# A change to a kernel

A Trainium2 kernel in raw Bass. Each change is traced through the code before it is run; then its result is given, and at the end why.

## The inputs

From the reference program:

~~~python
D_MODEL = 1024
BATCH = 1
SEQ = 1024
DEPTH = 1
ATTN_Q_HEADS = 8
ATTN_KV_HEADS = 2
HEAD_DIM = 64
ATTN_WIDTH = ATTN_Q_HEADS * HEAD_DIM
KV_WIDTH = ATTN_KV_HEADS * HEAD_DIM
WINDOW = 128
ATTN_BLOCK = 128
N_REL_BUCKETS = 32
REL_MAX_DISTANCE = 128
SSM_HEADS = 8
SSM_HEAD_DIM = 64
SSM_WIDTH = SSM_HEADS * SSM_HEAD_DIM
SSM_STATE = 128
SSM_GROUPS = 2
SSM_BC = SSM_GROUPS * SSM_STATE
SSM_CONV = 4
SSM_CHUNK = 256
MIX_WIDTH = ATTN_WIDTH + SSM_WIDTH
IN_SPLITS = (ATTN_WIDTH, KV_WIDTH, KV_WIDTH, SSM_WIDTH, SSM_WIDTH, SSM_BC, SSM_BC, SSM_HEADS)
IN_PROJ_WIDTH = sum(IN_SPLITS)
D_FF = 2816
FFN_CONV = 3
NORM_EPS = 1e-6
N_MOD = 6
kernel_name = "hymba_swa_sink_ssd_convffn_adaln"
_drawn_inputs = setup_inputs
def setup_inputs(seed: int = 0) -> dict:
    key = jax.random.key(seed)
    ks = iter(jax.random.split(key, 32))
    f32 = jnp.float32
    nrm = lambda shape, scale: jax.random.normal(next(ks), shape, f32) * scale
    gain = lambda shape: 1.0 + nrm(shape, 0.05)
    x = nrm((BATCH, SEQ, D_MODEL), 1.0)
    c = nrm((BATCH, D_MODEL), 1.0)
    rel_bias = nrm((N_REL_BUCKETS, ATTN_Q_HEADS), 0.5)
    w_ada = nrm((DEPTH, D_MODEL, N_MOD * D_MODEL), D_MODEL ** -0.5)
    b_ada = nrm((DEPTH, N_MOD * D_MODEL), 0.02)
    pre_mix_w = gain((DEPTH, D_MODEL))
    w_in = nrm((DEPTH, D_MODEL, IN_PROJ_WIDTH), D_MODEL ** -0.5)
    attn_sinks = nrm((DEPTH, ATTN_Q_HEADS), 0.5)
    ssm_conv_w = nrm((DEPTH, SSM_CONV, SSM_WIDTH + 2 * SSM_BC), SSM_CONV ** -0.5)
    ssm_conv_b = nrm((DEPTH, SSM_WIDTH + 2 * SSM_BC), 0.02)
    dt0 = jnp.exp(jax.random.uniform(next(ks), (DEPTH, SSM_HEADS), f32,
                                     math.log(1e-3), math.log(1e-1)))
    ssm_dt_bias = dt0 + jnp.log(-jnp.expm1(-dt0))
    ssm_a_log = jnp.log(jax.random.uniform(next(ks), (DEPTH, SSM_HEADS), f32, 1.0, 16.0))
    ssm_d = gain((DEPTH, SSM_HEADS))
    ssm_norm_w = gain((DEPTH, SSM_WIDTH))
    w_out = nrm((DEPTH, MIX_WIDTH, D_MODEL), MIX_WIDTH ** -0.5)
    post_mix_w = gain((DEPTH, D_MODEL))
    pre_ffn_w = gain((DEPTH, D_MODEL))
    w_up = nrm((DEPTH, D_MODEL, 2 * D_FF), D_MODEL ** -0.5)
    ffn_conv_w = nrm((DEPTH, FFN_CONV, 2 * D_FF), FFN_CONV ** -0.5)
    ffn_conv_b = nrm((DEPTH, 2 * D_FF), 0.02)
    w_down = nrm((DEPTH, D_FF, D_MODEL), D_FF ** -0.5)
    post_ffn_w = gain((DEPTH, D_MODEL))
    return {"x": x, "c": c, "rel_bias": rel_bias, "w_ada": w_ada, "b_ada": b_ada,
            "pre_mix_w": pre_mix_w, "w_in": w_in, "attn_sinks": attn_sinks,
            "ssm_conv_w": ssm_conv_w, "ssm_conv_b": ssm_conv_b, "ssm_dt_bias": ssm_dt_bias,
            "ssm_a_log": ssm_a_log, "ssm_d": ssm_d, "ssm_norm_w": ssm_norm_w,
            "w_out": w_out, "post_mix_w": post_mix_w, "pre_ffn_w": pre_ffn_w,
            "w_up": w_up, "ffn_conv_w": ffn_conv_w, "ffn_conv_b": ffn_conv_b,
            "w_down": w_down, "post_ffn_w": post_ffn_w}
def setup_inputs(seed=0):
    import zlib
    import numpy as np
    out = dict(_drawn_inputs(seed))
    spreads = {}
    factors = {'attn_sinks': 8.0,
     'ssm_conv_b': 6.025,
     'ssm_d': 7.838,
     'ssm_norm_w': 2.685,
     'ffn_conv_b': 5.793}
    for name, (base, spread) in spreads.items():
        noise = np.random.default_rng([zlib.crc32(name.encode()), seed]).standard_normal(out[name].shape)
        drawn = base * np.exp(spread * noise) if base else spread * noise
        out[name] = __import__('jax').numpy.asarray(drawn.astype(out[name].dtype))
    for name, factor in factors.items():
        out[name] = (out[name] * factor).astype(out[name].dtype)
    return out
~~~

## The kernel

This version passes the check below. Parts that the changes do not touch are left out, as marked.

~~~python
import math
from contextlib import ExitStack
import numpy as np
import concourse.bass as bass
from concourse import mybir
D = 1024
T = 1024
P = 128
KT = D // P
NB = T // P
H = 8
HD = 64
NPAIR = H // 2
GROUPS = 2
FF = 2816
FT = FF // P
NBUCKET = 32
EXT = 3 * P
EPS = 1e-6
NEG = -1e30
U_IN, U_DT, U_OUT = 0, 14, 19
PRODUCTS = 7
# ... lines 23 to 29 stand in the diff
SLOT = [14, 15, 16, 17, 18, 19, 20, 21, 0, 1, 2, 3, 8, 9, None, 4, 5, 6, 7]
# ... lines 31 to 37 left out
N_SMALL, N_LATE = 10, 10
N_CONV_ROWS = 40
N_FFN_ROWS = 88
N_MOD_ROWS = 64
# ... lines 42 to 44 left out
    squares = np.concatenate([
        np.eye(P), i[:, None] <= i[None, :], i[:, None] > i[None, :], np.eye(P)[::-1]], axis=1)
# ... lines 47 to 57 left out
def hybrid_layer_kernel(nc, x, c, rel_bias, w_ada, b_ada, pre_mix_w, w_in, attn_sinks, ssm_conv_w,
# ... lines 59 to 66 left out
    x2, out2 = x[0], out[0]
    w_in2, w_out2, w_up2, w_down2, w_ada2 = w_in[0], w_out[0], w_up[0], w_down[0], w_ada[0]
    bias_d = nc.dram_tensor("bias_by_distance", (H, EXT), f32).ap()
    x1_d = nc.dram_tensor("residual_after_mixer", (T, D), f32).ap()
    f_d = nc.dram_tensor("ffn_hidden", (FF, T), f32).ap()
    t_d = nc.dram_tensor("down_weight_sums", (FF, D), f32).ap()
    ctx = ExitStack()
    with ctx:
        def sb(name, shape, dt=f32):
            return ctx.enter_context(nc.sbuf_tensor(name, shape, dt))
        def sem(name):
            return ctx.enter_context(nc.semaphore(name))
        with nc.sbuf_tensor("big", [P, FT, T], f32) as big:
# ... lines 80 to 85 left out
        with nc.sbuf_tensor("spare", [P, 2 * KT, T], f32) as spare:
            pass
        a_hi = sb("a_hi", [P, KT, T], f32r)
        a_lo = sb("a_lo", [P, KT, T], f32r)
        raw = sb("raw", [P, 2, T])
        w_hi = sb("w_hi", [P, 2, T], f32r)
        w_lo = sb("w_lo", [P, 2, T], f32r)
        with nc.sbuf_tensor("scratch", [P, 4 * T], f32) as scratch:
# ... lines 94 to 96 left out
        gate_rows = sb("gate_rows", [P, 2, D])
        sq = sb("sq", [P, 3 * P])
        ones = sb("ones", [P, P])
        cols = sb("cols", [P, 280])
        modc = sb("modc", [P, 32])
        ca = sb("ca", [P, 2, KT])
# ... lines 103 to 106 left out
        ident, upper, strict = sq[:, 0:P], sq[:, P:2 * P], sq[:, 2 * P:3 * P]
# ... lines 108 to 110 left out
        def bank(b, n=1):
            return ps[:, b * 512:(b + n) * 512]
        def ring(t, u):
            return t[:, u % 2, :]
        def flat(tiles):
# ... lines 116 to 125 stand in the diff
            return big[:, SLOT[n], i * P:(i + w) * P]
# ... lines 127 to 148 left out
        rows = scratch[:, 2048:2560].rearrange("p (t n) -> p t n", t=4)
        post_bc = big[:, 20:22, :]
        x_sq = big[:, 12, :]
        hot_sb = scratch[0:NBUCKET + 1, 2560:2560 + EXT]
        rb_sb = scratch[0:NBUCKET + 1, 2944:2944 + H]
# ... lines 154 to 158 left out
        t1_sum = scratch[:, 2048:4096].rearrange("p (k t) -> p k t", k=4)
# ... lines 160 to 177 left out
        EARLY, MIDDLE, LATE = (0, 256), (256, 384), (384, 512)
        REST = (256, 512)
        PARTS = (EARLY, MIDDLE, LATE)
        TOKEN_SPLITS = [("b11", 0), ("b11", 1), ("b21", 0), ("b21", 1), ("t1", EARLY), ("t2", EARLY), ("t4", EARLY),
# ... lines 182 to 187 stand in the diff
        def token_part(ap, part):
            return ap[:, 2 * part:2 * part + 2, :] if isinstance(part, int) else ap[:, :, part[0]:part[1]]
# ... lines 190 to 208 left out
        def f_tile(k):
            return big[:, F_PLACE[k], :]
# ... lines 211 to 243 left out
        def x1T_bank(b):
# ... lines 245 to 254 stand in the diff
        s_x1l = sem("x1_reloaded")
        s_out = [sem(f"out_stored{i}") for i in range(2)]
        s_pool, s_pc = sem("pool_constants"), sem("pool_chain")
        s_cs = sem("silu_c_ready")
        s_sq, s_rs = sem("x_squares_summed"), sem("x_rstd_ready")
        s_xn, s_xT, s_xe = sem("xn_ready"), sem("xn_transposed"), sem("xnT_evacuated")
        s_acc = sem("ada_chunk_summed")
        s_rT, s_cols = sem("vector_rows_transposed"), sem("columns_ready")
        s_mp, s_mod = sem("mod_sums_in_psum"), sem("mod_ready")
        s_h, s_hA = sem("h_even_tiles_modulated"), sem("h_odd_tiles_modulated")
        s_hhi, s_hlo = sem("h_hi_ready"), sem("h_lo_ready")
        s_whi, s_wlo, s_wu = sem("w_hi_ready"), sem("w_lo_ready"), sem("w_unit_used")
        s_evA, s_evD = sem("psum_freed_by_act"), sem("psum_freed_by_dve")
        s_c0, s_th, s_si = sem("conv_first_tap"), sem("tanh_done"), sem("silu_done")
        s_ext, s_exs = sem("bias_vectors_in_psum"), sem("bias_vectors_ready")
# ... lines 270 to 289 left out
        s_q2, s_r2, s_n2 = sem("x1_squares"), sem("x1_rstd"), sem("x1_normalised")
# ... lines 291 to 298 stand in the diff
        s_uh, s_ul = sem("up_weights_hi"), sem("up_weights_lo")
        s_up, s_cp, s_ad = sem("up_product_done"), sem("up_product_copied"), sem("up_block_assembled")
# ... lines 301 to 308 stand in the diff
        s_dc, s_da = sem("down_product_copied"), sem("down_block_assembled")
# ... lines 310 to 313 left out
        def loaded(u):
            return 16 * (u // 2 + 1 + min(2, u // 2 + 1) - (u > U_DT and u % 2 == U_DT % 2)
                         - 2 * (u >= U_OUT + 6))
# ... lines 317 to 340 stand in the diff
            sp.dma_start(rows[0:32, 1, :], ssm_conv_w[0].rearrange("t (m n) -> (t m) n", n=P)).then_inc(s_small, 16)
            sp.dma_start(rows[32:40, 1, :], ssm_conv_b[0].rearrange("(r n) -> r n", n=P)).then_inc(s_small, 16)
            fw = ffn_conv_w[0].rearrange("t (m n) -> (t m) n", n=P)
            sp.dma_start(rows[0:88, 2, :], fw[0:88, :]).then_inc(s_small, 16)
            sp.dma_start(rows[0:44, 3, :], fw[88:132, :]).then_inc(s_small, 16)
            sp.dma_start(rows[44:88, 3, :], ffn_conv_b[0].rearrange("(r n) -> r n", n=P)).then_inc(s_small, 16)
# ... lines 347 to 358 stand in the diff
                                 (hv[:, EA, :], ssm_a_log), (hv[:, DD, :], ssm_d), (normw[:, :], ssm_norm_w),
                                 (gate_rows[:, 0, :], b_ada[:, 2 * D:3 * D]),
                                 (gate_rows[:, 1, :], b_ada[:, 5 * D:6 * D]),
                                 (post_bc[:, 0, :], post_mix_w), (post_bc[:, 1, :], post_ffn_w)]:
# ... lines 363 to 389 stand in the diff
                for chunk_no in {2: [6], 3: [7], 4: [8], 5: [9, 10], 6: [11]}.get(n, []):
                    load_chunk(chunk_no)
            def load_xr(b):
                sp.dma_start(xr[:, b % 2, :], x2[b * P:(b + 1) * P, :]).then_inc(s_xr[b % 2], 16)
            def load_out(k, done):
                sp.dma_start(w_out_at(k), w_out2[k * P:(k + 1) * P, :]).then_inc(done, 16)
            for k in range(2):
                sp.wait_ge(s_wlo, U_OUT + k - 1)
# ... lines 398 to 404 stand in the diff
            sp.wait_ge(s_wlo, U_OUT + 4)
            load_xr(0)
            load_xr(1)
            def load_pair(p, par):
                for half in range(2):
                    dst = raw_pair(par)[:, half * T:(half + 1) * T].rearrange("p (k n) -> p k n", k=KT)
# ... lines 411 to 415 left out
            sp.wait_ge(s_wlo, U_OUT + KT)
            load_pair(0, 0)
            for b in range(NB):
                sp.wait_ge(s_mx, b + 1)
                sp.dma_start(x1_d[b * P:(b + 1) * P, :], xr[:, b % 2, :]).then_inc(s_x1[b % 2], 16)
                if b + 2 < NB:
# ... lines 422 to 428 stand in the diff
                if not isinstance(k, int) or k > 0:
# ... lines 430 to 453 left out
            def load_rhs(s):
                j, k = divmod(s, KH)
                table, high, half = {J1: (w_down2, 0, 0), J2: (w_down2, 1, 0), J5: (t_d, 0, 0), J6: (t_d, 1, 1),
                                     J3: (w_down2, 1, 1), J7: (t_d, 0, 1), J4: (t_d, 1, 0)}[j]
                row = (high * KH + k) * P
# ... lines 459 to 469 stand in the diff
            sp.wait_ge(s_ul, 4 * (FT - 2) + 4)
            for s in range(DOWN_RING):
# ... lines 472 to 513 left out
        def _(pool):
# ... lines 515 to 518 left out
            def link(ins):
                chain[0] += 1
                ins.then_inc(s_pc, 1)
                pool.wait_ge(s_pc, chain[0])
            def rstd(dst, src, width, done):
                link(pool.tensor_scalar(src, src, 1.0 / width, EPS, ALU.mult, ALU.add))
                power = minus_half if src.shape[1] == 1 else minus_half.to_broadcast(list(src.shape))
                pool.tensor_tensor(dst, src, power, ALU.pow).then_inc(done, 1)
            def x_rstd(b):
# ... lines 528 to 540 stand in the diff
# ... lines 541 to 590 left out
            for b in range(NB):
                pool.wait_ge(s_dq, b + 1 + (4 if b < 4 else 8))
                link(pool.tensor_tensor(st[:, 88 + b:89 + b], st[:, 88 + b:89 + b], st[:, 96 + b:97 + b], ALU.add))
# ... lines 594 to 608 stand in the diff
            def x_evacuate(b):
                act.wait_ge(s_xT, b + 1)
                act.activation(xnT[:, :, b * P:(b + 1) * P],
                               bank(2 * (b % 3), 2).rearrange("p (k t) -> p k t", k=KT), ACT.Copy).then_inc(s_xe, 1)
            def split_hi(u, du=0):
                slot = u % 2
                act.wait_ge(s_w[slot], du * 8 + loaded(u))
                if u >= 2:
                    act.wait_ge(s_wu, du + (u - 1))
# ... lines 618 to 649 stand in the diff
                    m = CONV.index(n)
                    act.activation(proj(n), src, ACT.Identity, scale=cols[:, C_CONV + 24 + m:C_CONV + 25 + m],
                                   bias=cols[:, C_CONV + 32 + m:C_CONV + 33 + m]).then_inc(s_c0, 1)
# ... lines 653 to 681 left out
            def probs_evacuate(u):
# ... lines 683 to 685 left out
                src = bank(6).rearrange("p (e k q) -> p e k q", e=2, k=2)
                dst = probT[:, (u % 2) * 512:(u % 2 + 1) * 512].rearrange("p (e k q) -> p e k q", e=2, k=2)
                k0 = 1 if u < NPAIR else 0
                act.activation(dst[:, :, k0:, :], src[:, :, k0:, :], ACT.Copy).then_inc(s_pe, 1)
# ... lines 690 to 696 stand in the diff
                    .then_inc(s_bias, 1)
            for n in range(1, U_OUT):
                if n + 1 == U_DT:
                    act.wait_ge(s_late, 16 * N_LATE)
                    act.wait_ge(s_wu, n)
# ... lines 702 to 729 left out
# ... lines 730 to 736 stand in the diff
                    act.wait_ge(s_wu, U_OUT)
                act.activation(a_hi[:, k, :], w_out_at(k), ACT.Copy).then_inc(s_whi, 1)
            def mixed_squares(b):
                act.wait_ge(s_wu, U_OUT + b + 1)
# ... lines 741 to 767 left out
            def token_hi(n):
                name, part = TOKEN_SPLITS[n]
                if n == 0:
# ... lines 771 to 784 stand in the diff
            evacuate(U_OUT - 1)
# ... lines 786 to 892 left out
            def up_pair(p, par, second=False, before=None):
# ... lines 894 to 909 left out
# ... lines 910 to 916 stand in the diff
                    act.wait_ge(s_up, PRODUCTS * (FT - 1) + (4 if s >= 2 else 3))
                act.activation(rhs_op(s)[0], down_rhs(s), ACT.Copy).then_inc(s_rh, 1)
# ... lines 919 to 925 stand in the diff
                    act.wait_ge(s_ls, KH * (J5, J6, J3, J7).index(j) + k + 1)
# ... lines 927 to 934 left out
            squares = [0]
# ... lines 936 to 974 left out
        def _(dve):
            chain = [0]
            def link(ins):
                chain[0] += 1
                ins.then_inc(s_dv, 1)
                dve.wait_ge(s_dv, chain[0])
# ... lines 981 to 1019 stand in the diff
                dve.scalar_tensor_tensor(out=modc[:, 16 * n + 8:16 * n + 16], in0=modc[:, 16 * n + 8:16 * n + 16],
                                         scalar=1.0, in1=cols[:, 48 + 8 * n:56 + 8 * n],
                                         op0=ALU.add, op1=ALU.mult).then_inc(s_mod, 1)
            def take_gate(n, half):
                part = gate_rows[:, n, half * 512:(half + 1) * 512]
                link(dve.tensor_tensor(part, bank(GATE_BANKS[2 * n + half]), part, ALU.add))
                dve.tensor_tensor(part, part, post_bc[:, n, half * 512:(half + 1) * 512], ALU.mult).then_inc(s_mod, 1)
            def split_lo(u, du=0):
# ... lines 1028 to 1037 stand in the diff
                                  modc[:, 16 * n + k:16 * n + k + 1], ALU.mult, ALU.add).then_inc(done, 1)
# ... lines 1039 to 1051 stand in the diff
                    dve.wait_ge(s_c0, CONV_BY_TIME.index(n) + 1)
                tap = C_CONV + 8 * (3 - d) + m
                ins = dve.scalar_tensor_tensor(out=proj(n)[:, d:], in0=bank(2 * (n % 2), 2)[:, 0:T - d],
# ... lines 1055 to 1136 left out
            def ssd_rows(i):
# ... lines 1138 to 1145 left out
                dve.tensor_tensor(cbm, bank(7)[:, 0:256].rearrange("p (g l) -> p g l", g=2),
                                  upper.unsqueeze(1).to_broadcast([P, 2, P]), ALU.mult).then_inc(s_cbm, 1)
            def ssd_weights(i):
                dve.wait_ge(s_cbm, i + 1)
                for g in range(GROUPS):
                    dve.wait_ge(s_E, 2 * i + g + 1)
# ... lines 1152 to 1158 stand in the diff
                if n - 2 in SILU:
# ... lines 1160 to 1167 left out
                for chunk_no in {0: [4], 1: [5], 2: [6, 7], 3: [8], 4: [9], 5: [10, 11]}.get(n, []):
                    sum_chunk(chunk_no)
                if n == 4:
# ... lines 1171 to 1184 stand in the diff
                    dve.tensor_tensor(slot(TE), slot(TE), slot(DT), ALU.mult)
# ... lines 1186 to 1219 left out
            def normalise_x1(b):
                dve.wait_ge(s_r2, b + 1)
                dve.tensor_scalar(xn2[:, b % 2, :], xr[:, b % 2, :], st[:, 40 + b:41 + b], None,
                                  ALU.mult).then_inc(s_n2, 1)
            def token_sum(name, n):
                c0, c1 = PARTS[n]
                b11, b12 = x1nT[:, 0:4, c0:c1], x1nT[:, 0:4, 512 + c0:512 + c1]
                b21, b22 = x1nT[:, 4:8, c0:c1], x1nT[:, 4:8, 512 + c0:512 + c1]
# ... lines 1228 to 1250 stand in the diff
                if name == "t3":
# ... lines 1252 to 1490 left out
        def _(pe):
            pe.wait_ge(s_const, 48)
            def x_transpose(b):
                pe.wait_ge(s_xn, b + 1)
                if b >= 3:
                    pe.wait_ge(s_xe, b - 2)
                for k in range(KT):
# ... lines 1498 to 1512 stand in the diff
                    src = n * 512 + f * P
# ... lines 1514 to 1534 stand in the diff
                        mm = pe.matmul(out, lhs_of[a], rhs_of(b, j), start=first and p == 0, stop=last and p == 2)
                return mm
            def features(banks, u, halves=(0, 1), before=None, after=None):
                for k in range(KT):
                    if before:
                        before(k)
                    cs = slice(k * P, (k + 1) * P)
# ... lines 1542 to 1558 left out
            def score(u):
                i, j = u // NPAIR, u % NPAIR
# ... lines 1561 to 1567 stand in the diff
                    mm = pe.matmul(bank(4 + e)[:, k0:2 * P], blk(Q + j, i)[rs],
                                   blk(K, i + 1 - w, w)[rs], start=True, stop=True)
# ... lines 1570 to 1582 left out
            def values(u):
# ... lines 1584 to 1587 left out
                for e in range(2):
                    h = j + 4 * e
                    k0 = 1 if i == 0 else 0
                    for kb in range(k0, 2):
                        at = (u % 2) * 512 + (2 * e + kb) * P
                        mm = pe.matmul(bank(7)[:, h * HD:(h + 1) * HD], probT[:, at:at + P],
                                       blk(V, i - 1 + kb)[:, e * HD:(e + 1) * HD],
                                       start=(kb == k0), stop=(kb == 1))
# ... lines 1596 to 1607 stand in the diff
# ... lines 1608 to 1655 left out
            def beside(n):
                u = 3 * (n - A0)
                steps = {0: [(score, u), (probs_transpose, u - 2)],
                         2: [(values, u - 2)],
                         3: [(score, u + 1), (probs_transpose, u - 1)],
                         5: [(probs_transpose, u), (values, u - 1)],
# ... lines 1662 to 1671 stand in the diff
                            sum_gate(10 + half, GATE_BANKS[2 + half])
# ... lines 1673 to 1682 left out
                    if n >= A0:
                        for step, v in steps.get(k, []):
# ... lines 1685 to 1694 stand in the diff
# ... lines 1695 to 1923 left out
~~~

## The check

Each version is built for the chip and then run in the instruction-level simulator with its race detector on. The run must end, and the outputs must be finite and agree with the reference within bounds. A version can fail by a data race, a semaphore race, a deadlock, NaN or inf, wrong values, a read of memory that it has not written, or a refusal by the build. The simulator fills memory that was never written with NaN and refuses most reads of bytes that still belong to an earlier tile. The race detector takes semaphore waits and drains, with what follows from them, as order. Queue order serves between TensorE's matmuls and transposes, except in the row-tile case below; on another engine it does not order a compute instruction's write after an earlier compute instruction's read, whatever the distance. It also counts as data races, when nothing orders them, two engines on one PSUM bank and 32-partition quadrant, reads included; two matmuls from different row tiles of one tiling mode into one bank and quadrant; and two Pool instructions in which different Q7 cores both read or both write the same 16 partitions, the cores being counted from each operand's start partition. A wait on an engine's compute instruction covers its earlier compute instructions. Most reads of SBUF or PSUM bytes last written under another tensor's name are refused, padding included.

## Change 1, to the kernel above

~~~diff
--- before.py
+++ after.py
@@ -23,7 +23,8 @@
 KH = FT // 2
 DOWN_STEPS = PRODUCTS * KH
 DOWN_RING = 4
-F_SEMS = 6
+ADA_SLOT = (0, 2, 1, 3)
+ADA_USES = 5
 SSM_W = H * HD
 Q, K, V, CC, XS, BB, Z = 0, 4, 5, 6, 8, 12, 15
 COLUMN = [0, 1, 2, 3, 4, 5, 16, 17, 6, 7, 8, 9, 14, 15, 18, 10, 11, 12, 13]
@@ -116,10 +117,15 @@
             return tiles.rearrange("p a b -> p (a b)")
         xnT = big[:, 14:22, :]
         acc = flat(big[:, 8:14, :])
-        chunk = [flat(big[:, 4 * s:4 * s + 4, :]).rearrange("p (j n) -> p j n", j=KT) for s in range(2)]
+        chunk = [flat(tiles).rearrange("p (j n) -> p j n", j=KT)
+                 for tiles in (big[:, 0:4, :], big[:, 4:8, :], spare[:, 4:8, :], spare[:, 12:16, :])]
         x1nT = big[:, 0:8, :]
         def x_in(b):
-            return (raw if b % 4 < 2 else gate_rows)[:, b % 2, :]
+            return spare[:, b if b < 4 else b + 4, :]
+        def ada_slot(n):
+            return ADA_SLOT[n] if n < 4 else n % 2
+        def ada_loaded(n):
+            return 16 * (1 if n < 4 else n // 2)
         def proj(n):
             return big[:, SLOT[n], :]
         def blk(n, i, w=1):
@@ -182,6 +188,10 @@
                         ("b22", EARLY), ("t1", MIDDLE), ("t2", MIDDLE), ("t4", MIDDLE), ("t1", LATE), ("t2", LATE),
                         ("t4", LATE), ("b22", REST), ("t3", EARLY), ("t3", REST)]
         N_SPLITS = len(TOKEN_SPLITS)
+        TOKEN_SUMS = [("t1", EARLY), ("t2", EARLY), ("t4", EARLY), ("t1", MIDDLE), ("t2", MIDDLE), ("t4", MIDDLE),
+                      ("t1", LATE), ("t2", LATE), ("t4", LATE), ("t3", EARLY), ("t3", REST)]
+        def sums_to(name, part):
+            return TOKEN_SUMS.index((name, part)) + 1
         def token_source(name):
             return {"b11": x1nT[:, 0:4, 0:512], "b21": x1nT[:, 4:8, 0:512], "t1": t1_sum, "t2": x1nT[:, 0:4, 0:512],
                     "t4": x1nT[:, 4:8, 0:512], "b22": x1nT[:, 4:8, 512:1024], "t3": x1nT[:, 0:4, 512:1024]}[name]
@@ -245,10 +255,9 @@
             return 2 if b < NB - 2 else b - 2
         s_const = sem("c_and_constants_loaded")
         s_small, s_late = sem("early_vectors_loaded"), sem("late_vectors_loaded")
-        s_x = [sem(f"x_block_loaded{i}") for i in range(4)]
-        s_ada = [[sem(f"ada_chunk_loaded{i}_half{j}") for j in range(2)] for i in range(2)]
+        s_xf = [sem(f"x_or_f_tile_loaded{i}") for i in range(NB)]
+        s_wb = [sem(f"weight_rows_loaded{i}") for i in range(8)]
         s_w = [sem(f"w_unit_loaded{i}") for i in range(2)]
-        s_wm = [sem(f"middle_w_out_loaded{i}") for i in range(2)]
         s_bd, s_bw = sem("bias_vectors_stored"), sem("bias_windows_loaded")
         s_xr = [sem(f"x_reloaded{i}") for i in range(2)]
         s_x1 = [sem(f"x1_stored{i}") for i in range(2)]
@@ -291,8 +300,7 @@
         s_T2, s_e2 = sem("x1_transposed"), sem("x1T_evacuated")
         s_wr = sem("w_out_tile_used_up")
         s_z0 = sem("z_halved")
-        s_t1, s_t2, s_t4 = sem("token_t1_summed"), sem("token_t2_summed"), sem("token_t4_summed")
-        s_t3 = sem("token_t3_summed")
+        s_tk = sem("token_sums_made")
         s_bh, s_bl = sem("token_operand_hi"), sem("token_operand_lo")
         s_uw = [sem(f"up_pair_loaded{i}") for i in range(2)]
         s_us, s_uq = sem("up_weight_sums"), sem("up_pool_chain")
@@ -301,8 +309,6 @@
         s_u0, s_uc, s_u1 = sem("up_first_tap"), sem("up_second_tap"), sem("up_taps_done")
         s_ge, s_f, s_fst = sem("gelu_done"), sem("f_ready"), sem("f_stored")
         s_tw, s_ts, s_tst = sem("down_rows_loaded"), sem("down_weight_sums_made"), sem("down_weight_sums_stored")
-        s_fr = [sem(f"f_reloaded{i}") for i in range(F_SEMS)]
-        s_dw = [sem(f"down_rhs_loaded{i}") for i in range(DOWN_RING)]
         s_rh, s_rl = sem("down_rhs_hi"), sem("down_rhs_lo")
         s_lh, s_ll, s_ls = sem("down_lhs_hi"), sem("down_lhs_lo"), sem("down_lhs_summed")
         s_dp, s_dt = sem("down_step_done"), sem("down_tile_done")
@@ -317,24 +323,38 @@
         @block.sync
         def _(sp):
             def load_x(b):
-                if b >= 4:
-                    sp.wait_ge(s_xT, b - 3)
-                sp.dma_start(x_in(b), x2[b * P:(b + 1) * P, :]).then_inc(s_x[b % 4], 16)
+                sp.dma_start(x_in(b), x2[b * P:(b + 1) * P, :]).then_inc(s_xf[b], 16)
             def load_chunk(n):
-                if n >= 2:
+                if n >= 6:
                     sp.wait_ge(s_acc, n - 1)
+                elif n >= 4:
+                    sp.wait_ge(s_mp, 1)
                 for half in range(2):
                     js = slice(half * KT // 2, (half + 1) * KT // 2)
-                    sp.dma_start(chunk[n % 2][:, js, :], w_ada2[:, n * 512:(n + 1) * 512]
-                                 .rearrange("(p j) n -> p j n", j=KT)[:, js, :]).then_inc(s_ada[n % 2][half], 16)
+                    sp.dma_start(chunk[ada_slot(n)][:, js, :], w_ada2[:, n * 512:(n + 1) * 512]
+                                 .rearrange("(p j) n -> p j n", j=KT)[:, js, :])\
+                        .then_inc(s_wb[2 * ada_slot(n) + half], 16)
+            in_src = w_in2.rearrange("(k p) n -> p k n", p=P)
+            def load_in(n):
+                dst = ring(raw, n).rearrange("p (k n) -> p k n", k=KT)
+                c0 = COLUMN[n] * P
+                if n < K:
+                    for e in range(2):
+                        h = n + 4 * e
+                        sp.dma_start(dst[:, :, e * HD:(e + 1) * HD],
+                                     in_src[:, :, h * HD:(h + 1) * HD]).then_inc(s_w[n % 2], 16)
+                else:
+                    sp.dma_start(dst, in_src[:, :, c0:c0 + P]).then_inc(s_w[n % 2], 16)
             load_x(0)
             load_x(1)
+            sp.dma_start(sq[:, :], squares[:, 0:3 * P]).then_inc(s_const, 16)
+            for b in range(2, 5):
+                load_x(b)
             sp.dma_start(ca[:, 0, :], c.rearrange("o (p j) -> p (o j)", j=KT)).then_inc(s_const, 16)
-            sp.dma_start(sq[:, :], squares[:, 0:3 * P]).then_inc(s_const, 16)
             sp.dma_start(flip, squares[:, 3 * P:]).then_inc(s_const, 16)
+            for b in range(5, NB):
+                load_x(b)
             load_chunk(0)
-            load_x(2)
-            load_x(3)
             for m, (r0, v) in enumerate([(0, b_ada), (48, pre_mix_w), (56, pre_ffn_w)]):
                 n = v.shape[1] // P
                 sp.dma_start(rows[r0:r0 + n, 0, :], v[0].rearrange("(r n) -> r n", n=P)).then_inc(s_small, 16)
@@ -347,12 +367,10 @@
             sp.dma_start(hot_sb, hot).then_inc(s_small, 16)
             sp.wait_ge(s_pool, 1)
             sp.dma_start(rb_sb[0:NBUCKET, :], rel_bias).then_inc(s_small, 16)
+            load_chunk(2)
+            for n in range(2):
+                load_in(n)
             load_chunk(1)
-            load_x(4)
-            load_x(5)
-            load_chunk(2)
-            load_x(6)
-            load_x(7)
             load_chunk(3)
             def load_late():
                 for dst, row in [(hv[:, SINK, :], attn_sinks), (hv[:, DTB, :], ssm_dt_bias),
@@ -363,27 +381,12 @@
                     sp.dma_start(dst, row.to_broadcast([P, row.shape[-1]])).then_inc(s_late, 16)
                 sp.dma_start(raw_dt[:, :, :], w_in2.rearrange("(k p) n -> p k n", p=P)[:, :, 18 * P:18 * P + H])\
                     .then_inc(s_late, 16)
-            in_src = w_in2.rearrange("(k p) n -> p k n", p=P)
-            def load_in(n):
-                dst = ring(raw, n).rearrange("p (k n) -> p k n", k=KT)
-                c0 = COLUMN[n] * P
-                if n < K:
-                    for e in range(2):
-                        h = n + 4 * e
-                        sp.dma_start(dst[:, :, e * HD:(e + 1) * HD],
-                                     in_src[:, :, h * HD:(h + 1) * HD]).then_inc(s_w[n % 2], 16)
-                else:
-                    sp.dma_start(dst, in_src[:, :, c0:c0 + P]).then_inc(s_w[n % 2], 16)
-            for n in range(U_OUT):
-                if n < 2:
-                    sp.wait_ge(s_xT, 5 + n)
-                else:
-                    sp.wait_ge(s_wlo, n - 1)
+            load_chunk(4)
+            load_chunk(5)
+            for n in range(2, U_OUT):
+                sp.wait_ge(s_wlo, n - 1)
                 if n != U_DT:
                     load_in(n)
-                if n == 1:
-                    load_chunk(4)
-                    load_chunk(5)
                 if n == 2:
                     sp.wait_ge(s_hlo, KT)
                     load_late()
@@ -398,7 +401,7 @@
                 load_out(k, s_w[(U_OUT + k) % 2])
             sp.wait_ge(s_pv, N_PAIRS)
             for k in range(2, 6):
-                load_out(k, s_wm[k // 4])
+                load_out(k, s_wb[4 + k // 4])
             for k in range(6, KT):
                 sp.wait_ge(s_wlo, U_OUT + k - 5)
                 load_out(k, s_w[(U_OUT + k) % 2])
@@ -422,7 +425,7 @@
                     sp.wait_ge(s_n2, b + 1)
                     sp.wait_ge(s_x1[b % 2], 16 * (b // 2 + 1))
                     load_xr(b + 2)
-            sp.wait_ge(s_t3, 2)
+            sp.wait_ge(s_tk, sums_to("t3", REST))
             sp.wait_ge(s_bl, TOKEN_SPLITS.index(("t3", EARLY)))
             load_pair(1, 1)
             def load_sums(k):
@@ -459,11 +462,11 @@
                 if s >= DOWN_RING:
                     sp.wait_ge(s_rl, s - DOWN_RING + 1)
                 sp.dma_start(down_rhs(s), table[row:row + P, half * 512:(half + 1) * 512])\
-                    .then_inc(s_dw[s % DOWN_RING], 16)
+                    .then_inc(s_wb[s % DOWN_RING], 16)
             def load_f(k):
-                if k >= F_SEMS:
-                    sp.wait_ge(s_fr[k % F_SEMS], 16 * (k // F_SEMS))
-                sp.dma_start(f_tile(k), f_d[k * P:(k + 1) * P, :]).then_inc(s_fr[k % F_SEMS], 16)
+                if k >= NB:
+                    sp.wait_ge(s_xf[k % NB], 16 * (k // NB + 1))
+                sp.dma_start(f_tile(k), f_d[k * P:(k + 1) * P, :]).then_inc(s_xf[k % NB], 16)
             p = FT - 1
             pair_traffic(FT // 2 - 1, 0, last=True)
             load_sums(KH - 1)
@@ -528,13 +531,12 @@
                 pool.wait_ge(s_sq, b + 1)
                 rstd(st[:, 8 + b:9 + b], st[:, b:b + 1], D, s_rs)
             pool.wait_ge(s_pool, 3)
-            for b in range(2):
+            for b in range(NB):
                 x_rstd(b)
             pool.wait_ge(s_exs, 1)
             pool.dma_start(bias_d, ext_sb).then_inc(s_bd, 16)
-            for b in range(2, NB):
-                x_rstd(b)
             pool.wait_ge(s_bd, 16)
+            pool.wait_ge(s_mp, 2)
             for e in range(2):
                 src = bass.AP(bias_d.tensor, 4 * e * EXT, [[1, P], [EXT, NPAIR], [1, 2 * P]])
                 pool.dma_start(bias[:, :, e, :], src).then_inc(s_bw, 16)
@@ -594,15 +596,13 @@
                 rstd(st[:, 104 + b:105 + b], st[:, 88 + b:89 + b], D, s_dr)
         @block.scalar
         def _(act):
-            act.wait_ge(s_const, 48)
-            act.activation(ca[:, 1, :], ca[:, 0, :], ACT.Silu).then_inc(s_cs, 1)
             chain = [0]
             def link(ins):
                 chain[0] += 1
                 ins.then_inc(s_ac, 1)
                 act.wait_ge(s_ac, chain[0])
             def x_squares(b):
-                act.wait_ge(s_x[b % 4], 16 * (b // 4 + 1))
+                act.wait_ge(s_xf[b], 16)
                 if b >= 1:
                     act.wait_ge(s_sq, b)
                 act.activation(x_sq, x_in(b), ACT.Square, accum_out=st[:, b:b + 1]).then_inc(s_sq, 1)
@@ -618,32 +618,41 @@
                 act.activation(ring(w_hi, u), ring(raw, u), ACT.Copy).then_inc(s_whi, 1)
             for b in range(NB):
                 x_squares(b)
+                if b == 2:
+                    act.wait_ge(s_const, 48)
+                    act.activation(ca[:, 1, :], ca[:, 0, :], ACT.Silu).then_inc(s_cs, 1)
                 if b >= 3:
                     x_evacuate(b - 3)
-            x_evacuate(NB - 3)
-            x_evacuate(NB - 2)
-            split_hi(0)
-            x_evacuate(NB - 1)
+            for b in range(NB - 3, NB):
+                x_evacuate(b)
             def h_modulate(k):
                 act.activation(xnT[:, k, :], xnT[:, k, :], ACT.Identity, scale=modc[:, 8 + k:9 + k],
                                bias=modc[:, k:k + 1]).then_inc(s_hA, 1)
             def h_hi(k):
                 act.wait_ge(s_hA if k % 2 else s_h, k // 2 + 1)
                 act.activation(a_hi[:, k, :], xnT[:, k, :], ACT.Copy).then_inc(s_hhi, 1)
+            split_hi(0)
             act.wait_ge(s_mod, 1)
             act.wait_ge(s_xe, NB)
             h_hi(0)
             h_modulate(1)
-            for k in range(2, KT, 2):
-                h_modulate(k + 1)
-                h_hi(k - 1)
-                h_hi(k)
-            h_hi(KT - 1)
+            h_hi(1)
+            split_hi(1)
+            h_hi(2)
+            h_modulate(3)
+            h_hi(3)
+            act.wait_ge(s_mod, 2)
+            h_hi(4)
+            h_modulate(5)
+            h_hi(5)
+            h_hi(6)
+            h_modulate(7)
+            h_hi(7)
             def evacuate(n):
                 act.wait_ge(s_wu, n + 1)
                 src = bank(2 * (n % 2), 2)
                 if n == V + 1:
-                    act.wait_ge(s_mod, 6)
+                    act.wait_ge(s_mod, 7)
                 if n == U_DT:
                     act.activation(dt_rows, src[0:16, :], ACT.Copy).then_inc(s_dtT, 1)
                 elif n in CONV:
@@ -690,7 +699,6 @@
             def maybe(step, u):
                 if 0 <= u < N_PAIRS:
                     step(u)
-            split_hi(1)
             for j in range(NPAIR):
                 act.wait_ge(s_flp, j + 1)
                 act.activation(bias[:, j], bank(4 + j).rearrange("p (e k) -> p e k", e=2), ACT.Copy)\
@@ -730,7 +738,7 @@
             def w_out_hi(k):
                 u = U_OUT + k
                 if 2 <= k < 6:
-                    act.wait_ge(s_wm[k // 4], 32)
+                    act.wait_ge(s_wb[4 + k // 4], 16 + 32)
                 else:
                     act.wait_ge(s_w[u % 2], loaded(u))
                 if k == 0:
@@ -771,14 +779,14 @@
                     act.wait_ge(s_yo, NB)
                     act.wait_ge(s_cb, NB)
                 if name in ("t1", "t2", "t4"):
-                    act.wait_ge({"t1": s_t1, "t2": s_t2, "t4": s_t4}[name], PARTS.index(part) + 1)
+                    act.wait_ge(s_tk, sums_to(name, part))
                     if part == EARLY:
                         act.wait_ge(s_wr, {"t1": 2, "t2": 4, "t4": 6}[name])
                 elif name == "b22":
                     act.wait_ge(s_wu, U_OUT + NB)
                     act.wait_ge(s_e2, 2 * NB - 4 if part == EARLY else 2 * NB)
                 elif name == "t3":
-                    act.wait_ge(s_t3, 1 if part == EARLY else 2)
+                    act.wait_ge(s_tk, sums_to(name, part))
                 act.activation(token_part(token_op(name)[0], part), token_part(token_source(name), part), ACT.Copy)\
                     .then_inc(s_bh, 1)
             open_ssd(0)
@@ -910,7 +918,7 @@
                 gate_first_tap(p)
             def down_hi(s):
                 j, k = divmod(s, KH)
-                act.wait_ge(s_dw[s % DOWN_RING], 16 * (s // DOWN_RING + 1))
+                act.wait_ge(s_wb[s % DOWN_RING], 16 * (ADA_USES + s // DOWN_RING + 1))
                 if s >= DOWN_RING:
                     act.wait_ge(s_dp, s - DOWN_RING + 1)
                 else:
@@ -919,7 +927,7 @@
                 if j in (J1, J2):
                     f_no = k + KH * (j == J2)
                     if f_no < FT - 1:
-                        act.wait_ge(s_fr[f_no % F_SEMS], 16 * (f_no // F_SEMS + 1))
+                        act.wait_ge(s_xf[f_no % NB], 16 * (f_no // NB + 2))
                     else:
                         act.wait_ge(s_f, FT)
                 elif j != J4:
@@ -981,39 +989,42 @@
             def normalise(b):
                 dve.wait_ge(s_rs, b + 1)
                 dve.tensor_scalar(x_in(b), x_in(b), st[:, 8 + b:9 + b], None, ALU.mult).then_inc(s_xn, 1)
-            def sum_chunk(n):
+            def sum_chunk(n, js=range(KT)):
                 if n == 0:
                     dve.wait_ge(s_cs, 1)
-                dve.wait_ge(s_ada[n % 2][0], 16 * (n // 2 + 1))
+                slot = ada_slot(n)
+                dve.wait_ge(s_wb[2 * slot], ada_loaded(n))
                 part = acc[:, n * 512:(n + 1) * 512]
-                link(dve.tensor_scalar(part, chunk[n % 2][:, 0, :], ca[:, 1, 0:1], None, ALU.mult))
-                for j in range(1, KT):
+                link(dve.tensor_scalar(part, chunk[slot][:, 0, :], ca[:, 1, 0:1], None, ALU.mult))
+                for j in js[1:]:
                     if j == KT // 2:
-                        dve.wait_ge(s_ada[n % 2][1], 16 * (n // 2 + 1))
-                    ins = dve.scalar_tensor_tensor(out=part, in0=chunk[n % 2][:, j, :], scalar=ca[:, 1, j:j + 1],
+                        dve.wait_ge(s_wb[2 * slot + 1], ada_loaded(n))
+                    ins = dve.scalar_tensor_tensor(out=part, in0=chunk[slot][:, j, :], scalar=ca[:, 1, j:j + 1],
                                                    in1=part, op0=ALU.mult, op1=ALU.add)
-                    if j < KT - 1:
+                    if j < js[-1]:
                         link(ins)
                 ins.then_inc(s_acc, 1)
-            normalise(0)
-            normalise(1)
-            sum_chunk(0)
+            LOW = range(KT // 2)
+            for b in range(NB):
+                normalise(b)
+            sum_chunk(0, LOW)
             dve.wait_ge(s_rT, 1)
             link(dve.tensor_copy(cols[:, :], bank(7)[:, 0:280]))
             conv_cols = cols[:, C_CONV:C_CONV + N_CONV_ROWS]
             dve.tensor_scalar(conv_cols, conv_cols, 0.5, None, ALU.mult).then_inc(s_cols, 1)
             dve.wait_ge(s_ext, 1)
             dve.tensor_copy(ext_sb, bank(6)[0:H, 0:EXT]).then_inc(s_exs, 1)
-            sum_chunk(1)
-            normalise(2)
-            normalise(3)
-            sum_chunk(2)
-            normalise(4)
-            normalise(5)
-            normalise(6)
-            normalise(7)
-            sum_chunk(3)
+            sum_chunk(2, LOW)
             dve.wait_ge(s_cols, 1)
+            def take_part(n, half):
+                a = 16 * n + 4 * half
+                for c0 in (a, a + 8):
+                    ins = dve.tensor_tensor(modc[:, c0:c0 + 4], bank(6)[:, EXT + c0:EXT + c0 + 4],
+                                            cols[:, 24 * n + c0 - 16 * n:24 * n + c0 - 16 * n + 4], ALU.add)
+                link(ins)
+                dve.scalar_tensor_tensor(out=modc[:, a + 8:a + 12], in0=modc[:, a + 8:a + 12],
+                                         scalar=1.0, in1=cols[:, 48 + 8 * n + 4 * half:52 + 8 * n + 4 * half],
+                                         op0=ALU.add, op1=ALU.mult).then_inc(s_mod, 1)
             def take_columns(n):
                 link(dve.tensor_tensor(modc[:, 16 * n:16 * n + 16], bank(6)[:, EXT + 16 * n:EXT + 16 * n + 16],
                                        cols[:, 24 * n:24 * n + 16], ALU.add))
@@ -1028,10 +1039,6 @@
                 dve.wait_ge(s_whi, du + (u + 1))
                 dve.tensor_tensor(ring(w_lo, u), ring(raw, u), ring(w_hi, u).bitcast(f32), ALU.subtract)\
                     .then_inc(s_wlo, 1)
-            dve.wait_ge(s_mp, 1)
-            take_columns(0)
-            dve.wait_ge(s_mod, 1)
-            dve.wait_ge(s_xe, NB)
             def modulate(tiles, k, n, c0, w, done):
                 part = tiles[:, k, c0:c0 + w]
                 dve.tensor_scalar(part, part, modc[:, 16 * n + 8 + k:16 * n + 9 + k],
@@ -1039,13 +1046,30 @@
             def h_lo(tiles, k, c0, w, done):
                 dve.tensor_tensor(a_lo[:, k, c0:c0 + w], tiles[:, k, c0:c0 + w],
                                   a_hi[:, k, c0:c0 + w].bitcast(f32), ALU.subtract).then_inc(done, 1)
+            def low_tile(k):
+                dve.wait_ge(s_hhi, k + 1)
+                h_lo(xnT, k, 0, T, s_hlo)
+            dve.wait_ge(s_mp, 1)
+            take_part(0, 0)
+            dve.wait_ge(s_mod, 1)
+            dve.wait_ge(s_xe, NB)
             modulate(xnT, 0, 0, 0, T, s_h)
             split_lo(0)
-            for k in range(KT):
-                if k % 2 == 0 and k + 2 < KT:
-                    modulate(xnT, k + 2, 0, 0, T, s_h)
-                dve.wait_ge(s_hhi, k + 1)
-                h_lo(xnT, k, 0, T, s_hlo)
+            modulate(xnT, 2, 0, 0, T, s_h)
+            low_tile(0)
+            low_tile(1)
+            split_lo(1)
+            sum_chunk(1, LOW)
+            low_tile(2)
+            sum_chunk(3, LOW)
+            low_tile(3)
+            dve.wait_ge(s_mp, 2)
+            take_part(0, 1)
+            dve.wait_ge(s_mod, 2)
+            modulate(xnT, 4, 0, 0, T, s_h)
+            modulate(xnT, 6, 0, 0, T, s_h)
+            for k in range(4, KT):
+                low_tile(k)
             def conv_tap(n, d):
                 m = CONV.index(n)
                 if d == 1:
@@ -1152,7 +1176,6 @@
                     dg = decay[:, g, :].rearrange("p (h l) -> p h l", h=4)
                     dve.tensor_tensor(dg, dg, cbm[:, g, :].unsqueeze(1).to_broadcast([P, 4, P]),
                                       ALU.mult).then_inc(s_W, 1)
-            split_lo(1)
             for n in range(U_OUT + 2):
                 if n == U_OUT + 1:
                     ssd_weights(0)
@@ -1171,14 +1194,14 @@
                     dve.wait_ge(s_late, 16 * N_LATE)
                     dve.tensor_scalar(nsink, hv[:, SINK, :], -1.0, None, ALU.mult)
                     for half in range(2):
-                        dve.wait_ge(s_mp, 2 + half)
+                        dve.wait_ge(s_mp, 3 + half)
                         take_gate(0, half)
                 if n == 5:
-                    dve.wait_ge(s_mp, 4)
+                    dve.wait_ge(s_mp, 5)
                     take_columns(1)
                 if n == V + 1:
                     for half in range(2):
-                        dve.wait_ge(s_mp, 5 + half)
+                        dve.wait_ge(s_mp, 6 + half)
                         take_gate(1, half)
                 if n == U_DT + 3:
                     dve.wait_ge(s_dtA, 4)
@@ -1228,23 +1251,23 @@
                 blocks = NB - 2 + n
                 if name == "t1":
                     dve.wait_ge(s_e2, 2 * blocks - 1)
-                    dve.tensor_tensor(t1_sum[:, :, c0:c1], b12, b11, ALU.subtract).then_inc(s_t1, 1)
+                    dve.tensor_tensor(t1_sum[:, :, c0:c1], b12, b11, ALU.subtract).then_inc(s_tk, 1)
                 elif name == "t2":
-                    dve.wait_ge(s_t1, n + 1)
+                    dve.wait_ge(s_tk, sums_to("t1", PARTS[n]))
                     dve.wait_ge(s_e2, 2 * blocks)
                     if n == 0:
                         dve.wait_ge(s_bl, 2)
-                    dve.tensor_tensor(b11, b22, t1_sum[:, :, c0:c1], ALU.subtract).then_inc(s_t2, 1)
+                    dve.tensor_tensor(b11, b22, t1_sum[:, :, c0:c1], ALU.subtract).then_inc(s_tk, 1)
                 else:
-                    dve.wait_ge(s_t2, n + 1)
+                    dve.wait_ge(s_tk, sums_to("t2", PARTS[n]))
                     if n == 0:
                         dve.wait_ge(s_bl, 4)
-                    dve.tensor_tensor(b21, b21, b11, ALU.subtract).then_inc(s_t4, 1)
+                    dve.tensor_tensor(b21, b21, b11, ALU.subtract).then_inc(s_tk, 1)
             def t3_sum(part):
                 c0, c1 = part
                 b12 = x1nT[:, 0:4, 512 + c0:512 + c1]
-                dve.wait_ge(s_t1, PARTS.index(EARLY if part == EARLY else LATE) + 1)
-                dve.tensor_tensor(b12, x1nT[:, 4:8, 512 + c0:512 + c1], b12, ALU.subtract).then_inc(s_t3, 1)
+                dve.wait_ge(s_tk, sums_to("t1", EARLY if part == EARLY else LATE))
+                dve.tensor_tensor(b12, x1nT[:, 4:8, 512 + c0:512 + c1], b12, ALU.subtract).then_inc(s_tk, 1)
             def token_lo(n):
                 name, part = TOKEN_SPLITS[n]
                 hi, lo = (token_part(op, part) for op in token_op(name))
@@ -1498,15 +1521,6 @@
                     mm = pe.transpose(bank(2 * (b % 3), 2)[:, k * P:(k + 1) * P],
                                       x_in(b)[:, k * P:(k + 1) * P], ident)
                 mm.then_inc(s_xT, 1)
-            x_transpose(0)
-            x_transpose(1)
-            pe.wait_ge(s_small, 16 * N_SMALL)
-            c0 = 0
-            for m, n in enumerate([N_MOD_ROWS, N_CONV_ROWS, N_FFN_ROWS, N_FFN_ROWS]):
-                mm = pe.transpose(bank(7)[:, c0:c0 + n], rows[0:n, m, :], ident[0:n, 0:n])
-                c0 += n
-            mm.then_inc(s_rT, 1)
-            pe.matmul(bank(6)[0:H, 0:EXT], rb_sb, hot_sb, start=True, stop=True).then_inc(s_ext, 1)
             def sum_columns(n, col):
                 pe.wait_ge(s_acc, n + 1)
                 for f in range(4):
@@ -1514,21 +1528,36 @@
                     mm = pe.matmul(bank(6)[:, col + f:col + f + 1], acc[:, src:src + P], ones[:, 0:1],
                                    start=True, stop=True)
                 return mm
+            def chunk_columns(n):
+                slot = ada_slot(n)
+                pe.wait_ge(s_wb[2 * slot + 1], ada_loaded(n))
+                pe.wait_ge(s_cs, 1)
+                for f in range(4):
+                    col = EXT + 4 * n + f
+                    for j in range(KT // 2, KT):
+                        pe.matmul(bank(6)[:, col:col + 1], chunk[slot][:, j, f * P:(f + 1) * P], ca[:, 1, j:j + 1],
+                                  start=j == KT // 2, stop=False)
+                    if f == 0:
+                        pe.wait_ge(s_acc, (0, 2, 1, 3).index(n) + 1)
+                    src = n * 512 + f * P
+                    mm = pe.matmul(bank(6)[:, col:col + 1], acc[:, src:src + P], ones[:, 0:1], start=False, stop=True)
+                return mm
             def sum_gate(n, b):
                 pe.matmul(bank(b), ones[:, :], acc[:, n * 512:(n + 1) * 512], start=True, stop=True)\
                     .then_inc(s_mp, 1)
-            x_transpose(2)
-            x_transpose(3)
+            for b in range(NB):
+                x_transpose(b)
+            pe.wait_ge(s_small, 16 * N_SMALL)
+            c0 = 0
+            for m, n in enumerate([N_MOD_ROWS, N_CONV_ROWS, N_FFN_ROWS, N_FFN_ROWS]):
+                mm = pe.transpose(bank(7)[:, c0:c0 + n], rows[0:n, m, :], ident[0:n, 0:n])
+                c0 += n
+            mm.then_inc(s_rT, 1)
             pe.wait_ge(s_pool, 2)
+            pe.matmul(bank(6)[0:H, 0:EXT], rb_sb, hot_sb, start=True, stop=True).then_inc(s_ext, 1)
             pe.wait_ge(s_exs, 1)
-            sum_columns(0, EXT)
-            sum_columns(1, EXT + 4)
-            x_transpose(4)
-            sum_columns(2, EXT + 8)
-            x_transpose(5)
-            x_transpose(6)
-            x_transpose(7)
-            sum_columns(3, EXT + 12).then_inc(s_mp, 1)
+            chunk_columns(0)
+            chunk_columns(2).then_inc(s_mp, 1)
             def split_products(outs, lhs_of, rhs_of, first, last):
                 for p, (a, b) in enumerate(((0, 0), (0, 1), (1, 0))):
                     for j, out in enumerate(outs):
@@ -1561,7 +1590,7 @@
                 if u >= 1:
                     pe.wait_ge(s_sb, u)
                 else:
-                    pe.wait_ge(s_mod, 6)
+                    pe.wait_ge(s_mod, 7)
                 k0, w = (P, 1) if i == 0 else (0, 2)
                 for e in range(2):
                     rs = slice(e * HD, (e + 1) * HD)
@@ -1596,12 +1625,12 @@
                 mm.then_inc(s_pv, 1)
             def bias_flip():
                 pe.wait_ge(s_bw, 32)
-                pe.wait_ge(s_mod, 1)
+                pe.wait_ge(s_mod, 2)
                 for j in range(NPAIR):
                     pe.matmul(bank(4 + j), flip, bias[:, j], start=True, stop=True).then_inc(s_flp, 1)
             def v_transpose():
                 pe.wait_ge(s_evA, V + 1)
-                pe.wait_ge(s_mod, 4)
+                pe.wait_ge(s_mod, 5)
                 for i in range(NB):
                     mm = pe.transpose(bank(6, 2)[:, i * P:(i + 1) * P], blk(V, i), ident)
                 mm.then_inc(s_vT, 1)
@@ -1662,10 +1691,6 @@
                          6: [(score, u + 2)],
                          7: [(values, u)]}
                 def before(k):
-                    if n == 0:
-                        pe.wait_ge(s_hlo, k + 1)
-                    if n == 1 and k == 2:
-                        bias_flip()
                     if n == V + 1 and k == 2:
                         pe.wait_ge(s_acc, 12)
                         for half in range(2):
@@ -1685,10 +1710,30 @@
                             if 0 <= v < N_PAIRS:
                                 step(v)
                 return before
-            for n in range(U_OUT):
+            def unit_step(n, k):
+                cs = slice(k * P, (k + 1) * P)
+                return split_products([bank(2 * (n % 2) + hf) for hf in range(2)],
+                                      (ring(w_hi, n)[:, cs], ring(w_lo, n)[:, cs]),
+                                      lambda b, j: (a_hi, a_lo)[b][:, k, j * 512:(j + 1) * 512],
+                                      k == 0, k == KT - 1)
+            pe.wait_ge(s_xe, NB)
+            for k in range(KT // 2):
+                for n in range(2):
+                    pe.wait_ge(s_wlo, n + 1)
+                    pe.wait_ge(s_hlo, k + 1)
+                    unit_step(n, k)
+                if k == 1:
+                    chunk_columns(1)
+                    chunk_columns(3).then_inc(s_mp, 1)
+            for n in range(2):
+                for k in range(KT // 2, KT):
+                    pe.wait_ge(s_hlo, k + 1)
+                    if n == 1 and k == KT - 2:
+                        bias_flip()
+                    mm = unit_step(n, k)
+                mm.then_inc(s_wu, 1)
+            for n in range(2, U_OUT):
                 pe.wait_ge(s_wlo, n + 1)
-                if n == 0:
-                    pe.wait_ge(s_xe, NB)
                 bank_free(n)
                 if n == U_DT:
                     before = beside(n)
~~~

### Trace

1. Hunks in order.
- Constants: `F_SEMS` goes; `ADA_SLOT`, `ADA_USES` come.
- Buffers: `chunk` grows to four slots (big 0:4, big 4:8, spare 4:8, spare 12:16). `x_in` moves from `raw`/`gate_rows` to spare tiles 0..3 and 8..11.
- `TOKEN_SUMS`, `sums_to`; `s_t1..s_t4` merge into `s_tk`.
- Semaphores: `s_x`/`s_fr` become `s_xf[8]`; `s_ada`/`s_wm`/`s_dw` become `s_wb[8]`.
- SP: x loads lose their waits, `load_in(0)`, `load_in(1)` move up, and the chunk order is 0,2,1,3.
- Pool: all rstd first, then a new wait `s_mp` 2 before the bias windows.
- ACT: Silu inside the x loop, `split_hi(1)` moved, h steps split by `s_mod` 1 and 2.
- DVE: half sums (`LOW`), `take_part`, reordered low tiles.
- PE: `chunk_columns` on bank 6, units 0 and 1 interleaved, `s_mod`/`s_mp` counts raised by one.

2. Spare against `a_hi`/`a_lo`. Spare is 16 tiles of 4 KiB per partition, and `a_hi` plus `a_lo` are 8 and 8 declared straight after it is released. Taking them as aliases, x 0..3 lies on `a_hi` 0..3, x 4..7 on `a_lo` 0..3, chunk 1 on `a_hi` 4..7, and chunk 3 on `a_lo` 4..7.
- `h_hi(0)` follows `act.wait_ge(s_xe, NB)`; `s_xe` follows `s_xT`, so the transposes are finished. `low_tile(0..3)` follow DVE's own `s_xe` NB.
- `h_hi(4)` follows `s_mod` 2, which DVE raises after `s_mp` 2, which PE raises after reading chunks 1 and 3. `low_tile(4)` also follows `s_mp` 2.
Each `a_hi`/`a_lo` tile is written under its own name before PE reads it, through `s_hlo`.

3. Can a chunk slot be overwritten while PE still reads it? Chunk 4 goes to slot 0 over chunk 0 and chunk 5 to slot 1 over chunk 2. Both wait `s_mp` 1, raised by `chunk_columns(2).then_inc(s_mp, 1)`, after PE's waits for `s_acc` 1 and 2. Chunk 6 waits `s_acc` 5, the sum of chunk 4; chunk 7 waits 6. The last, chunk 11, waits 10, the sum of chunk 9. Sound.

4. Counts on `s_wb`. Chunks 0..3 wait 16; `ada_loaded(4)` = 32, for 6 it is 48, for 10 and 11 it is 80. Slots 0 and 1 end at 80 = 16 × `ADA_USES`. Down step 0 then waits 96, and step 4 waits 112. `s_wb[4]` holds 16 from chunk 1, then gains 32 from w_out tiles 2 and 3: the wait is `16 + 32`. `s_wb[5]` does the same for 4 and 5. Each reuse starts long after the earlier wait was met (`s_pv`). The Trainium skill's DMA page warns that two transfers in flight on one semaphore make partial counts meaningless; here the only wait during that pair is for the full sum, 48.

5. `s_xf`: x takes each to 16. `load_f(0)` brings 32 and ACT waits 16 × (0 + 2) = 32. `load_f(8)` first waits 32, and its consumer waits 48. `load_f(20)` waits `s_xf[4]` at 48 and its consumer waits 64. Consistent.

6. `s_acc` order. DVE sums 0, 2, 1, 3, giving 1, 2, 3, 4. PE waits `(0, 2, 1, 3).index(n) + 1`, namely 1, 3, 2, 4 for n = 0..3. With `LOW`, DVE makes j 0..3 and waits only half 0; `j < js[-1]` links j = 1, 2, and j = 3 raises `s_acc`. PE takes j 4..7 after waiting half 1, and `s_cs` covers `ca`. The total is the full contraction.

7. Does `start` in `chunk_columns` harm another open group? Per the Trainium skill's PSUM page, the first flag clears bits across the bank and quadrants but leaves data. Each column's group opens at j = 4 and closes with `stop=True` on the ones product before the next f opens. Units 0 and 1 stay open in banks 0,1 and 2,3, and these columns are in bank 6. The fp32 operands, 128×128 by 128×1, are legal.

8. Bank 6 against DVE. `chunk_columns(0)` waits `s_exs`, so the extract is read. `take_part(0, 0)` reads after `s_mp` 1; PE next writes bank 6 after `s_hlo` 2, raised by a DVE instruction behind that read. `take_part(0, 1)` reads after `s_mp` 2; PE's next bank-6 write is `bias_flip`, after `s_mod` 2. Bank 7's column copy precedes these on DVE and is linked.

9. Indices: chunks 0..3 fill columns 0..3, 4..7, 8..11, 12..15. Half 0 takes 0..3 and 8..11 (chunks 0 and 2), half 1 the rest. The gain slice is 48:52, then 52:56. Tiles 0..3 use half 0, and tiles 4..7 follow `s_mod` 2 on both engines. While DVE writes half 1, ACT's tile 3 reads columns 3 and 11: distinct bytes.

10. Deadlock? ACT: h 0, 1, `split_hi(1)`, h 2, 3, `s_mod` 2. DVE: mod 0, `split_lo(0)`, mod 2, low 0, 1, `split_lo(1)`, sum 1, low 2, sum 3, low 3, `s_mp` 2. PE needs `s_wlo` 2 and `s_hlo` 2, then `s_acc` 3 and 4. Low 2 needs `s_hhi` 3, which needs `s_h` 2, already raised by mod 2. Nothing here needs `s_mp` 2 earlier. Pool's `s_mp` 2 is raised after k = 1, long before the flip at unit 1, k = 6, waits `s_bw`. SP issues raw 0 and 1, chunks 1 and 3 before blocking on `s_mp` 1.

11. Removed waits: `load_in(0)` and `load_in(1)` waited on `s_xT` only because `raw` held x, which it no longer does. `load_in(2)` waits `s_wlo` 1, behind both readers. `s_wu` is raised for unit 0 only after `s_hlo` 8, so `evacuate(0)` into big 14 follows every `xnT` read. `x_sq` in big 12 precedes `sum_chunk(8)` through `s_sq`, `s_rs`.

12. Later counts: `s_mp` 3, 4 for gate 0, 5 for columns, 6, 7 for gate 1; `s_mod` is 2, then 4, 5, 7. The waits 5 and 7 match. Interleaved units use banks 0..3 after `s_xe` NB, `start` only at k = 0, `stop` at k = 7.

13. `s_tk`: EARLY t1, t2, t4 = 1..3, MIDDLE 4..6, LATE 7..9, t3 10 and 11. Inside the printed helpers the waits are for earlier positions. The calling order is in lines left out, so agreement with `TOKEN_SUMS` is not checked here. The placement of `bias` and `flip`, and whether another step ran at units 0 or 1, are also unseen.

14. Weighing: no fault follows from the printed lines. The riskiest new access is `h_hi(4)` over chunk 1's bytes in spare; `act.wait_ge(s_mod, 2)`, behind `dve.wait_ge(s_mp, 2)`, closes it. The forecast is a pass, with doubt left to the unseen call order.

Verdict before the run: it passes the check (chance of passing: 82 in 100).

### Result

The version passed the check.

## Why change 1 passed

A near version deadlocked:

~~~text
DeadlockException: Deadlock detected!
simulate(): machine quiescent with 28 timeline(s) still parked — deadlock:
  core 0 I-2342: parked on SemWait { wait: SyncWait { sync_type: semaphore, id: 134, ant_name: Some("x_rstd_ready"), wait_mode: sem_ge_imm, wait_value: Some(3), wait_reg: None }, receive_overhead_ns: 7 }
  core 0 I-4254: parked on SemWait { wait: SyncWait { sync_type: semaphore, id: 135, ant_name: Some("xn_ready"), wait_mode: sem_ge_imm, wait_value: Some(3), wait_reg: None }, receive_overhead_ns: 29 }
[cut]
~~~

From that version to this one:

~~~diff
--- before.py
+++ after.py
@@ -532,10 +532,8 @@
                 rstd(st[:, 8 + b:9 + b], st[:, b:b + 1], D, s_rs)
             pool.wait_ge(s_pool, 3)
-            for b in range(2):
+            for b in range(NB):
                 x_rstd(b)
             pool.wait_ge(s_exs, 1)
             pool.dma_start(bias_d, ext_sb).then_inc(s_bd, 16)
-            for b in range(2, NB):
-                x_rstd(b)
             pool.wait_ge(s_bd, 16)
             pool.wait_ge(s_mp, 2)
~~~

The easiest break was the order on Pool. After the change DVE runs `for b in range(NB):` `normalise(b)` first, and each call waits `s_rs` at b + 1. `dve.tensor_copy(ext_sb, ...)`, which raises `s_exs`, comes later and waits `s_ext`. PE raises `s_ext` only after all `x_transpose(b)`, each waiting `s_xn` at b + 1. So `s_exs` needs all eight rstd values.

This version closes that: Pool runs `x_rstd(b)` for all NB blocks before `pool.wait_ge(s_exs, 1)`. Pool's later wait on `s_mp` 2 needs PE, DVE, ACT and SP work that no longer needs anything from Pool in the printed lines.

The near version made two rstd values and then waited `s_exs`, with the other six behind that wait. Its message fits: one wait parked on `x_rstd_ready` at 3 and one on `xn_ready` at 3, likely `normalise(2)` and `x_transpose(2)`. Pool's own wait is not in the uncut text. The kernel before the change had the same two-then-wait split on Pool; there, of the eight blocks, DVE normalised only 0 and 1 before the copy, and PE transposed only those two before `s_ext`.

The deciding rule comes from the code: each engine meets its waits in program order, and the printed waits formed a cycle.

On a chip. No chip run of this version is shown, and a pass in the simulator leaves that open.

The trace in hindsight. The forecast was right. One remark is false, without effect on the verdict: step 9 has ACT's tile 3 read columns 3 and 11 while DVE writes half 1, but DVE runs `low_tile(3)`, which waits `s_hhi` 4, before `take_part(0, 1)`, so ACT has finished that read by then. The other recomputed steps hold. Step 10 came nearest to deciding it: its order of ACT, DVE, PE and SP around `s_mp` 2 recounts correctly. It starts after the x phase, though, and never tests `s_rs`, `s_xn`, `s_ext`, `s_exs` or Pool's rstd order, where the near version stopped; step 1 only lists "all rstd first". The counts in steps 4, 5, 6 and 12 recompute to the same values. Step 2 took the layout of `a_hi` and `a_lo` over spare as an assumption, and step 13 left the token-sum call order, the places of `bias` and `flip`, and other work at units 0 and 1 open. The pass settles those for the simulator only.

To carry over. When one engine's loop is lengthened to run all blocks ahead of a later signal, check that the engine feeding that loop does not wait on that later signal between its own blocks.
